# A change to a kernel

A Trainium2 kernel in Tile for eight cores. Each change is traced through the code before it is run; then its result is given, and at the end why.

## The inputs

From the reference program:

~~~python
D_MODEL = 1024
BATCH = 1
SEQ = 256
DEPTH = 2
GRID_W = 64
CTX_LEN = 256
N_MIXERS = 3
N_MOD = 6
EPS = 1e-6
S5_GROUP = 16
S5_GROUPS = D_MODEL // S5_GROUP
S5_STATE = 64
N_DIRS = 2
DT_MIN = 1e-3
DT_MAX = 1e-1
POOL_WINDOWS = (2, 4, 8, 16)
POOL_GROUPS = len(POOL_WINDOWS)
POOL_WIDTH = D_MODEL // POOL_GROUPS
FNET_GROUPS = 4
FNET_WIDTH = D_MODEL // FNET_GROUPS
D_FF = 2816
N_EXPERTS = 8
TOP_K = 2
D_FF_EXPERT = 3584
N_S5_LAYERS = (DEPTH - 1) // N_MIXERS + 1
N_POOL_LAYERS = (DEPTH - 2) // N_MIXERS + 1
N_FNET_LAYERS = (DEPTH - 3) // N_MIXERS + 1
N_DENSE_LAYERS = (DEPTH + 1) // 2
N_MOE_LAYERS = DEPTH // 2
kernel_name = "hybrid_s5_pool_fourier_moe_dit"
~~~

## The kernel

This version passes the check below. Parts that the changes do not touch are left out, as marked.

~~~python
import numpy as np
import ml_dtypes
import concourse.bass as bass
from concourse import mybir
DBG = None
BF = mybir.dt.bfloat16
F32 = mybir.dt.float32
ALU = mybir.AluOpType
# ... lines 9 to 15 stand in the diff
        "s5_lambda_re": g + (None,),
        "s5_lambda_im": g + (None,),
        "s5_log_step": g,
        "s5_b_re": g + (None, None),
        "s5_b_im": g + (None, None),
# ... lines 21 to 32 left out
def _consts():
    kk = np.concatenate([np.arange(9), [0.5], 8.0 * np.arange(64)]).astype(np.float32)
# ... lines 35 to 37 left out
    ident = np.eye(128)
    sel = np.zeros((128, 2, 64))
# ... lines 40 to 55 left out
    ones = np.ones((128, 128))
    bf = np.concatenate([ident, sel.reshape(128, 128)] + pools + [tri, ones], axis=1).astype(ml_dtypes.bfloat16)
    return np.ascontiguousarray(f32), np.ascontiguousarray(bf)
def kernel(tc, ins, outs):
    nc = tc.nc
    V, A, PL, T, SP = nc.vector, nc.scalar, nc.gpsimd, nc.tensor, nc.sync
    out = outs[0]
    dep = mybir.DependencyInfo(mybir.DependencyClass.Sync, mybir.DependencyReason.DATA)
    def after(i, m):
        tc.add_manual_dep(i.ins, m.ins.name, dep, reason="pace")
        return i
    def dump(name, ap):
        if DBG is None:
            return
        t = nc.dram_tensor("dbg_" + name, list(ap.shape), ap.dtype, kind="Internal")
        DBG[name] = "dbg_" + name
        SP.dma_start(out=t[:] if len(ap.shape) == 1 else t[:], in_=ap)
    pid_sp = SP.partition_id()
    pid_v = V.partition_id()
    cf_np, cb_np = _consts()
    cf_d = nc.inline_tensor(cf_np, name="cst_f32")
    cb_d = nc.inline_tensor(cb_np, name="cst_bf16")
# ... lines 78 to 84 left out
    ):
        def psa(shape=(128, 512), dt=F32):
            return PSA.tile(list(shape), dt, name="pa", tag="pa")
        def psb(shape=(128, 1024), dt=F32):
            return PSB.tile(list(shape), dt, name="pb", tag="pb")
        cur = {"A": 57344, "B": 114688, "G": 43008}
        def ralloc(reg, shape, dt, name):
            n = int(np.prod(shape[1:])) * (4 if dt == F32 else 2)
            t = R.tile(list(shape), dt, name=name, tag=name, offset=cur[reg])
            cur[reg] += (n + 31) // 32 * 32
            lim = {"A": 114688, "B": 172032, "G": 57344}[reg]
            assert cur[reg] <= lim, (name, cur[reg])
            return t
        def ct(shape, dt, name, off):
            return C.tile(list(shape), dt, name=name, tag=name, offset=off)
        def pt(shape, dt, name):
            return P.tile(list(shape), dt, name=name, tag=name)
# ... lines 102 to 104 left out
        cf = pt([128, 330], F32, "cf")
        cb = pt([128, 1024], BF, "cb")
        kk = cf[:, 0:74]
        iota = cf[:, 74:330]
        ident = cb[:, 0:128]
        sel = cb[:, 128:256].rearrange("p (s c) -> p s c", s=2)
        poolm = cb[:, 256:768].rearrange("p (w c) -> p w c", w=4)
# ... lines 112 to 129 stand in the diff
        SP.dma_start(out=wm[:, :, 1, :], in_=awv[0][:, :, bass.ds(pid_sp * 128 + 1024, 128)])
        rowt = pt([1, 3, 128], BF, "rowt")
# ... lines 132 to 167 stand in the diff
        V.scalar_tensor_tensor(sc2[:], sct[:], 1.0, ccol[:], ALU.add, ALU.mult)
        scb = pt([128, 8], BF, "scb")
        V.tensor_scalar(scb[:], sc2[:, 1, :], 0.5, None, ALU.mult)
        slhs = ralloc("G", [128, 8, 2, 64], BF, "slhs")
        for j in range(2):
            V.tensor_scalar(slhs[:, :, j, :], sc2[:, j, :].unsqueeze(2).to_broadcast([128, 8, 64]), 0.5, None, ALU.mult)
        lstb = ralloc("G", [8, 128], BF, "lstb")
# ... lines 175 to 182 left out
        lre, lim, dcol = lt[:, 0:8], lt[:, 8:16], lt[:, 24:32]
# ... lines 184 to 190 left out
        a_, yb = small(), small()
        V.tensor_tensor(a_, lre, step, ALU.mult)
        V.scalar_tensor_tensor(yb, lim, 1.0 / (2 * np.pi), step, ALU.mult, ALU.mult)
        th = small()
        A.activation(th, a_, ACTF.Tanh, scale=0.5)
        E = ralloc("G", [128, 8, 9], F32, "E")
        V.tensor_tensor(E[:], a_.unsqueeze(2).to_broadcast([128, 8, 9]), kk[:, 0:9].unsqueeze(1).to_broadcast([128, 8, 9]), ALU.mult)
        A.activation(E[:], E[:], ACTF.Exp)
        em1, t0 = small(), small()
# ... lines 200 to 224 stand in the diff
        V.scalar_tensor_tensor(nr, t1, -2.0, nr, ALU.mult, ALU.add)
        ni = PW[:, 1, :, 1]
        V.tensor_tensor(l2, lre, lre, ALU.mult)
        V.tensor_tensor(t1, lim, lim, ALU.mult)
        V.tensor_tensor(l2, l2, t1, ALU.add)
# ... lines 230 to 238 left out
        Bb = ralloc("G", [128, 2, 8, 16], BF, "Bb")
# ... lines 240 to 247 left out
        Bpad = ralloc("B", [128, 2, 8, 240], BF, "Bpad")
        PL.memset(Bpad[:], 0.0)
        PL.tensor_copy(Bpad[:, :, :, 112:128].rearrange("p a g h -> p (a g) h"), Bb[:].rearrange("p a g h -> p (a g) h"))
        Px = ralloc("A", [128, 2, 8, 9, 16], BF, "Px")
        A.activation(Px[:, 0].rearrange("p g k h -> p (g k) h"), PW[:, 0].rearrange("p g k -> p (g k)").unsqueeze(2).to_broadcast([128, 72, 16]), ACTF.Copy)
        A.activation(Px[:, 1].rearrange("p g k h -> p (g k) h"), PW[:, 1].rearrange("p g k -> p (g k)").unsqueeze(2).to_broadcast([128, 72, 16]), ACTF.Copy)
        m1 = ralloc("A", [128, 8, 9, 16], BF, "m1")
        m2 = ralloc("A", [128, 8, 9, 16], BF, "m2")
        Bp = ralloc("A", [128, 2, 8, 8, 16], BF, "Bp")
        def bx(t, n):
            return t.unsqueeze(2).to_broadcast([128, 8, n, 16])
        for i in range(2):
            V.tensor_tensor(m1[:, :, 0:8], Px[:, 0, :, 0:8], bx(Bb[:, i], 8), ALU.mult)
            V.tensor_tensor(m2[:, :, 0:8], Px[:, 1, :, 0:8], bx(Bb[:, 1 - i], 8), ALU.mult)
# ... lines 262 to 306 stand in the diff
            if s % 2 == 0:
                A.activation(sqs[:, 0, :], X[:, s, :], ACTF.Square, accum_out=ss0[:, s : s + 1])
            else:
                V.scalar_tensor_tensor(sqs[:, 1, :], X[:, s, :], 1.0, X[:, s, :], ALU.mult, ALU.mult, accum_out=ss0[:, s : s + 1])
        def rsq(dst, src, n, shape):
            V.tensor_scalar(dst, src, 1.0 / n, EPS, ALU.mult, ALU.add)
            PL.tensor_tensor(dst, dst, mhalf[:].to_broadcast(shape), ALU.pow)
# ... lines 314 to 326 left out
        for s in range(4):
            V.scalar_tensor_tensor(u[:, :, s, :], X[:, s, bass.ds(pid_v * 128, 128)].rearrange("p (g h) -> p g h", g=8), inv0[:, s : s + 1], modc[:, 1].rearrange("p (g h) -> p g h", g=8), ALU.mult, ALU.mult)
        V.tensor_tensor(u[:], u[:], modc[:, 2].rearrange("p (g h) -> p g h", g=8).unsqueeze(2).to_broadcast([128, 8, 4, 16]), ALU.add)
        xo = ralloc("G", [128, 4, 128], BF, "xo")
        V.tensor_copy(xo[:], X[:, :, bass.ds(pid_v * 128, 128)])
        xT = ct([128, 64, 4], F32, "xT", 7680)
        px = psa((128, 4, 64), BF)
# ... lines 334 to 339 stand in the diff
        V.tensor_copy(vc[:], pv[:])
        pa_ = psa((128, 12))
        for l in range(2):
            for t in range(6):
                for k in range(8):
# ... lines 345 to 350 stand in the diff
                inc = cc.remote_dma_broadcast_einops(dst, src, remote_sem=cc.sems[i], **kw)
                return cc.wait_inc(cc.sems[i], inc, acquire=[dst])
            ag(adag[:], adao[:], 0, "R p f -> S p R f")
            ada = pt([128, 2, 48], F32, "ada")
            for l in range(2):
                V.tensor_copy(ada[:, l].rearrange("p (r t) -> p r t", r=8), adag[:, :, 6 * l : 6 * l + 6])
# ... lines 357 to 367 left out
            wcols = pt([128, 3, 8], F32, "wcols")
            V.scalar_tensor_tensor(wcols[:, 0], ada[:, 0, 32:40], 1.0, vc[:, 8:16], ALU.add, ALU.mult)
            V.scalar_tensor_tensor(wcols[:, 1], ada[:, 1, 8:16], 1.0, vc[:, 0:8], ALU.add, ALU.mult)
            V.scalar_tensor_tensor(wcols[:, 2], ada[:, 1, 32:40], 1.0, vc[:, 16:24], ALU.add, ALU.mult)
            shb = pt([128, 2, 8], BF, "shb")
            V.tensor_copy(shb[:, 0], ada[:, 0, 24:32])
            V.tensor_copy(shb[:, 1], ada[:, 1, 24:32])
# ... lines 375 to 435 stand in the diff
            gt = ct([128, 256], BF, "gt", 16896)
            A.activation(gt[:], pg[:], ACTF.Tanh, bias=glubh[:], scale=0.5)
            gq = ct([128, 256], F32, "gq", 15872)
            V.scalar_tensor_tensor(gq[:], gt[:], 1.0, z[:].rearrange("p c t -> p (c t)"), ALU.add, ALU.mult)
            h1 = ct([128, 256], F32, "h1", 8704)
            V.scalar_tensor_tensor(h1[:], gq[:], gm0h[:], xT[:].rearrange("p c s -> p (c s)"), ALU.mult, ALU.add)
            h1b = ct([128, 256], BF, "h1b", 9728)
            V.tensor_copy(h1b[:], h1[:])
# ... lines 444 to 456 stand in the diff
            V.memset(bcol[:], 0.0)
            for i, wt in enumerate((wfg, wfu)):
                for f, (o, n) in enumerate(FT):
                    for k in range(8):
                        T.matmul(pbias[0:n, 3 * i + f : 3 * i + f + 1], wt[:, k, o : o + n], shb[:, 0, k : k + 1], start=(k == 0), stop=(k == 7))
            for f, (o, n) in enumerate(FT):
# ... lines 463 to 471 stand in the diff
            INV = ct([128, 256], F32, "INV", 14848)
            act = ct([128, 3, 256], BF, "act", 4096)
            ps_g = []
            for f, (o, n) in enumerate(FT):
                p2 = psa((128, 2, 256))
                for i, wt in enumerate((wfg, wfu)):
# ... lines 478 to 486 stand in the diff
                g1 = C.tile([128, 256], F32, name="g1_%d" % f, tag="g1_%d" % f, offset=5632)
                s1 = C.tile([128, 256], BF, name="s1_%d" % f, tag="s1_%d" % f, offset=6656)
                g2 = C.tile([128, 256], F32, name="g2_%d" % f, tag="g2_%d" % f, offset=7168)
                V.tensor_tensor(g1[0:n], p2[0:n, 0, :], INV[0:n], ALU.mult)
                A.activation(s1[0:n], g1[0:n], ACTF.Silu, bias=bcol[0:n, f : f + 1])
                V.tensor_tensor(g2[0:n], p2[0:n, 1, :], INV[0:n], ALU.mult)
                V.scalar_tensor_tensor(act[0:n, f], g2[0:n], bcol[0:n, 3 + f : 4 + f], s1[0:n], ALU.add, ALU.mult)
            ffo = ct([128, 8, 256], BF, "ffo", 10752)
            for m in range(4):
                p2 = psa((128, 2, 256))
# ... lines 497 to 507 left out
            for tt in range(2):
                ts_ = slice(128 * tt, 128 * tt + 128)
                T.matmul(ph2[:, tt], h1b[:, ts_], ident, start=True, stop=False)
                T.matmul(ph2[:, tt], h1l[:, ts_], ident, start=False, stop=False)
                for r in range(8):
                    T.matmul(ph2[:, tt], par[:, r, ts_], dg0[:], start=False, stop=(r == 7))
            h2o = ct([128, 2, 128], BF, "h2o", 5632)
# ... lines 515 to 521 stand in the diff
                for h in range(2):
                    pr_ = psa((128, 512))
                    for q in range(4):
                        k = 4 * h + q
                        gpt = P.tile([128, 128], BF, name="gpt", tag="gpt%d" % (k % 2))
                        V.tensor_scalar(gpt[:], ones, gp[:, v, k : k + 1], None, ALU.mult)
# ... lines 528 to 543 left out
            def inv_of(src, name, scr):
                ss = pt([128, 2], F32, "ss" + name)
                A.activation(scr[:, 0:1024], src[:, 0, :], ACTF.Square, accum_out=ss[:, 0:1])
                V.scalar_tensor_tensor(scr[:, 1024:2048], src[:, 1, :], 1.0, src[:, 1, :], ALU.mult, ALU.mult, accum_out=ss[:, 1:2])
                iv = pt([128, 2], F32, "iv" + name)
# ... lines 549 to 555 stand in the diff
            for tt in range(2):
                V.tensor_scalar(hn[:, tt], h2[:, tt], iv2[:, tt : tt + 1], None, ALU.mult)
            plt_ = ct([128, 8, 256], BF, "plt", 4096)
            for q in range(4):
                pp = psa((128, 2, 256))
# ... lines 561 to 567 left out
            h3 = ct([128, 2, 1024], BF, "h3", 15872)
# ... lines 569 to 595 left out
            selb = pt([128, 2], BF, "selb")
# ... lines 597 to 603 left out
            A.activation(rt[:, 2], rt[:, 1], ACTF.Tanh)
            V.tensor_scalar(rt[:, 2], rt[:, 2], 0.5, 0.5, ALU.mult, ALU.add)
            V.tensor_tensor(rt[:, 2], rt[:, 2], rt[:, 0], ALU.mult)
            V.tensor_tensor(rt[:, 3], rt[:, 0], iv3[:], ALU.mult)
            ppos = psa((128, 2))
            T.matmul(ppos[:, 0:1], tri, selb[:, 0:1], start=True, stop=True)
# ... lines 610 to 615 stand in the diff
                V.tensor_scalar(Pi[:, tt], iota, rt[:, 4, tt : tt + 1], rt[:, 3, tt : tt + 1], ALU.is_equal, ALU.mult)
# ... lines 617 to 684 stand in the diff
                    A.activation(mo[:, 2 * m : 2 * m + 2], p2[:], ACTF.Copy)
            dump("mo", mo[:])
            mp = RB0[:].rearrange("p (r t) -> p r t", r=8)
            ag(mp, mo[:], 5, "R p S f -> S p R f", rearr=True)
            ph4 = psa((128, 2, 128))
            for tt in range(2):
# ... lines 691 to 697 stand in the diff
            SP.dma_start(out=nf[:], in_=ins["norm_final"][:].partition_broadcast(128))
            scr4 = R.tile([128, 2048], BF, name="scr4", tag="scr4", offset=8192)
            iv4 = inv_of(h4, "4", scr4)
            for tt in range(2):
                o = R.tile([128, 1024], BF, name="o%d" % tt, tag="o%d" % tt, offset=16384 + 2048 * tt)
                V.scalar_tensor_tensor(o[:], h4[:, tt], iv4[:, tt : tt + 1], nf[:], ALU.mult, ALU.mult)
                SP.dma_start(out=out[0, 128 * tt : 128 * tt + 128, :], in_=o[:])
~~~

## The check

Each version is built for the chip and then run in the instruction-level simulator with its race detector on. The run must end, and the outputs must be finite and agree with the reference within bounds. A version can fail by a data race, a semaphore race, a deadlock, NaN or inf, wrong values, a read of memory that it has not written, or a refusal by the build. The simulator fills memory that was never written with NaN and refuses most reads of bytes that still belong to an earlier tile. Tile gives a tile its slot at its first write; tiles of one tag take their slots in the order in which the code first writes them, while other ready work may be reordered; a deadlock over slots is found when the kernel is built.

## Change 1, to the kernel above

~~~diff
--- before.py
+++ after.py
@@ -9,7 +9,6 @@
 ACTF = mybir.ActivationFunctionType
 S3 = ("core_a", "core_b", "hbm")
 EPS = 1e-6
-CAP = 128
 def input_shard_spec():
     g = (None, None, S3)
     return {
@@ -112,18 +111,25 @@
         tri = cb[:, 768:896]
         ones = cb[:, 896:1024]
         ccol = pt([128, 2, 8], BF, "ccol")
-        SP.dma_start(out=ccol[:, 0, :], in_=ins["c_ctx"][:].rearrange("(p k) -> p k", k=8))
-        SP.dma_start(out=ccol[:, 1, :], in_=ins["c"][0].rearrange("(p k) -> p k", k=8))
         lam = ralloc("G", [8, 2, 128], BF, "lam")
         lst = pt([8, 2], BF, "lst")
+        SP.dma_start(out=lst[:], in_=ins["s5_log_step"][0].rearrange("d g -> g d"))
         SP.dma_start(out=lam[:, 0, :].rearrange("g (d p) -> g d p", d=2), in_=ins["s5_lambda_re"][0].rearrange("d g p -> g d p"))
         SP.dma_start(out=lam[:, 1, :].rearrange("g (d p) -> g d p", d=2), in_=ins["s5_lambda_im"][0].rearrange("d g p -> g d p"))
-        SP.dma_start(out=lst[:], in_=ins["s5_log_step"][0].rearrange("d g -> g d"))
-        SP.dma_start(out=cb[:], in_=cb_d[:])
-        SP.dma_start(out=cf[:], in_=cf_d[:])
+        A.dma_start(out=cb[:, 0:128], in_=cb_d[:, 0:128])
+        A.dma_start(out=cf[:, 0:74], in_=cf_d[:, 0:74])
+        dsb = pt([8, 16], BF, "dsb")
+        SP.dma_start(out=dsb[:], in_=ins["s5_d"][0].rearrange("(g h) -> g h", g=8))
+        A.dma_start(out=ccol[:, 0, :], in_=ins["c_ctx"][:].rearrange("(p k) -> p k", k=8))
+        A.dma_start(out=ccol[:, 1, :], in_=ins["c"][0].rearrange("(p k) -> p k", k=8))
         X = ralloc("B", [128, 4, 1024], BF, "X")
         SP.dma_start(out=X[0:64], in_=ins["ctx"][0].rearrange("(p s) n -> p s n", s=4))
         SP.dma_start(out=X[64:128], in_=ins["x"][0].rearrange("(p s) n -> p s n", s=4))
+        Bsb = ralloc("G", [128, 2, 8, 16], BF, "Bsb")
+        Csb = ralloc("G", [128, 2, 128], BF, "Csb")
+        for d in range(2):
+            for i, n in enumerate(("s5_b_re", "s5_b_im")):
+                SP.dma_start(out=Bsb[64 * d : 64 * d + 64, i], in_=ins[n][0, d].rearrange("g p h -> p g h"))
         wm = ralloc("A", [128, 8, 2, 128], BF, "wm")
         awv = [ins["ada_w"][l].rearrange("(p k) n -> p k n", k=8) for l in range(2)]
         SP.dma_start(out=wm[:, :, 0, :], in_=awv[0][:, :, bass.ds(pid_sp * 128, 128)])
@@ -132,36 +138,61 @@
         SP.dma_start(out=rowt[:, 0, :], in_=ins["ada_b"][0:1, bass.ds(pid_sp * 128, 128)])
         SP.dma_start(out=rowt[:, 1, :], in_=ins["ada_b"][0:1, bass.ds(pid_sp * 128 + 1024, 128)])
         SP.dma_start(out=rowt[:, 2, :], in_=ins["norm_mix"][0:1, bass.ds(pid_sp * 128, 128)])
-        Bsb = ralloc("G", [128, 2, 8, 16], BF, "Bsb")
-        Csb = ralloc("G", [128, 2, 128], BF, "Csb")
-        for d in range(2):
-            for i, n in enumerate(("s5_b_re", "s5_b_im")):
-                SP.dma_start(out=Bsb[64 * d : 64 * d + 64, i], in_=ins[n][0, d].rearrange("g p h -> p g h"))
         for i, n in enumerate(("s5_c_re", "s5_c_im")):
             for d in range(2):
                 SP.dma_start(out=Csb[:, i, 64 * d : 64 * d + 64], in_=ins[n][0, d].rearrange("g h p -> (g h) p"))
-        dsb = pt([8, 16], BF, "dsb")
-        SP.dma_start(out=dsb[:], in_=ins["s5_d"][0].rearrange("(g h) -> g h", g=8))
+        A.dma_start(out=cb[:, 128:1024], in_=cb_d[:, 128:1024])
+        awb = ralloc("A", [128, 2, 8, 768], BF, "awb")
+        for l in range(2):
+            for h in range(2):
+                SP.dma_start(out=awb[:, l, 4 * h : 4 * h + 4], in_=awv[l][:, 4 * h : 4 * h + 4, bass.ds(pid_sp * 768, 768)])
         vr = ralloc("G", [53, 128], BF, "vr")
+        for l in range(2):
+            SP.dma_start(out=vr[41 + 6 * l : 47 + 6 * l], in_=ins["ada_b"][l, bass.ds(pid_sp * 768, 768)].rearrange("(t p) -> t p", p=128))
         SP.dma_start(out=vr[0:8], in_=ins["norm_mix"][1].rearrange("(k p) -> k p", p=128))
         SP.dma_start(out=vr[8:24], in_=ins["norm_ffn"][:].rearrange("l (k p) -> (l k) p", p=128))
         SP.dma_start(out=vr[24:32], in_=ins["pool_b"][0].rearrange("(k p) -> k p", p=128))
         SP.dma_start(out=vr[32:40], in_=ins["pool_scale"][0].rearrange("(k p) -> k p", p=128))
         SP.dma_start(out=vr[40:41], in_=ins["s5_glu_b"][:])
-        for l in range(2):
-            SP.dma_start(out=vr[41 + 6 * l : 47 + 6 * l], in_=ins["ada_b"][l, bass.ds(pid_sp * 768, 768)].rearrange("(t p) -> t p", p=128))
-        awb = ralloc("A", [128, 2, 8, 768], BF, "awb")
-        for l in range(2):
-            for h in range(2):
-                SP.dma_start(out=awb[:, l, 4 * h : 4 * h + 4], in_=awv[l][:, 4 * h : 4 * h + 4, bass.ds(pid_sp * 768, 768)])
         gluw = ct([128, 8, 128], BF, "gluw", 5632)
         SP.dma_start(out=gluw[:], in_=ins["s5_glu_w"][0].rearrange("(k p) n -> p k n", p=128))
+        wfg = ralloc("B", [128, 8, 352], BF, "wfg")
+        wfu = ralloc("B", [128, 8, 352], BF, "wfu")
+        wfd = ralloc("B", [128, 3, 1024], BF, "wfd")
+        SP.dma_start(out=wfg[:], in_=ins["ffn_w_gate"][0].rearrange("(k p) n -> p k n", p=128))
+        SP.dma_start(out=wfu[:], in_=ins["ffn_w_up"][0].rearrange("(k p) n -> p k n", p=128))
+        SP.dma_start(out=wfd[:, 0:2], in_=ins["ffn_w_down"][0, 0:256].rearrange("(k p) n -> p k n", p=128))
+        SP.dma_start(out=wfd[0:96, 2], in_=ins["ffn_w_down"][0, 256:352])
         poolw = pt([128, 8, 256], BF, "poolw")
         SP.dma_start(out=poolw[:], in_=ins["pool_w"][0].rearrange("g (k p) n -> p (g k) n", p=128))
         r9f = pt([128, 8, 9], BF, "r9f")
         SP.dma_start(out=r9f[:, :, 0:8], in_=ins["moe_router"][0].rearrange("(k p) e -> p k e", p=128))
+        SP.dma_start(out=cf[:, 74:330], in_=cf_d[:, 74:330])
+        gsrc = ins["moe_w_gate"][0, 0].rearrange("(k p) n -> p k n", p=128)
+        usrc = ins["moe_w_up"][0, 0].rearrange("(k p) n -> p k n", p=128)
+        dsrc = ins["moe_w_down"][0, 0].rearrange("(f p) n -> p f n", p=128)
+        wg, wu, wd = [None] * 4, [None] * 4, [None] * 4
+        def load_gu(i, up, m=None):
+            wl, src, base, nm = (wu, usrc, 57344, "wu%d") if up else (wg, gsrc, 0, "wg%d")
+            t = R.tile([128, 8, 896], BF, name=nm % i, tag=nm % i, offset=base + 14336 * i)
+            for h in range(2):
+                d_ = SP.dma_start(out=t[:, 4 * h : 4 * h + 4], in_=src[:, 4 * h : 4 * h + 4, 896 * i : 896 * i + 896])
+                if m is not None:
+                    after(d_, m)
+            wl[i] = t
+        def load_d(i, m=None):
+            t = R.tile([128, 7, 1024], BF, name="wd%d" % i, tag="wd%d" % i, offset=114688 + 14336 * i)
+            for a_, b_ in ((0, 4), (4, 7)):
+                d_ = SP.dma_start(out=t[:, a_:b_], in_=dsrc[:, 7 * i + a_ : 7 * i + b_, :])
+                if m is not None:
+                    after(d_, m)
+            wd[i] = t
+        load_gu(0, False)
+        load_gu(1, False)
         mhalf = pt([128, 1], F32, "mhalf")
         V.memset(mhalf[:], -0.5)
+        onef = pt([128, 128], F32, "onef")
+        V.memset(onef[:], 1.0)
         sct = pt([128, 2, 8], F32, "sct")
         A.activation(sct[:], ccol[:], ACTF.Tanh, scale=0.5)
         sc2 = pt([128, 2, 8], F32, "sc2")
@@ -200,25 +231,24 @@
         V.tensor_scalar(t0, th, -1.0, 1.0, ALU.mult, ALU.add)
         V.reciprocal(t0, t0)
         V.scalar_tensor_tensor(em1, th, 2.0, t0, ALU.mult, ALU.mult)
-        ph = ralloc("A", [128, 2, 8, 74], F32, "ph")
-        pr = ralloc("A", [128, 2, 8, 74], F32, "pr")
-        V.tensor_tensor(ph[:, 0], yb.unsqueeze(2).to_broadcast([128, 8, 74]), kk.unsqueeze(1).to_broadcast([128, 8, 74]), ALU.mult)
-        V.tensor_scalar(ph[:, 1], ph[:, 0], 0.25, None, ALU.add)
         MG = 12582912.0
-        V.tensor_scalar(pr[:], ph[:], MG, -MG, ALU.add, ALU.add)
-        V.tensor_tensor(ph[:], ph[:], pr[:], ALU.subtract)
         TPI = 6.283185
+        ph = ralloc("A", [128, 2, 8, 64], F32, "ph")
+        pr = ralloc("A", [128, 2, 8, 64], F32, "pr")
+        phs = ralloc("G", [128, 2, 8, 10], F32, "phs")
+        prs = ralloc("G", [128, 2, 8, 10], F32, "prs")
+        def phase(E_, ph_, pr_, k0, k1):
+            n = k1 - k0
+            E_.tensor_tensor(ph_[:, 0], yb.unsqueeze(2).to_broadcast([128, 8, n]), kk[:, k0:k1].unsqueeze(1).to_broadcast([128, 8, n]), ALU.mult)
+            E_.tensor_scalar(ph_[:, 1], ph_[:, 0], 0.25, None, ALU.add)
+            E_.tensor_scalar(pr_[:], ph_[:], MG, -MG, ALU.add, ALU.add)
+            E_.tensor_tensor(ph_[:], ph_[:], pr_[:], ALU.subtract)
+        phase(V, phs, prs, 0, 10)
         tr = ralloc("G", [128, 2, 8, 10], F32, "tr")
-        A.activation(tr[:].rearrange("p a g k -> p (a g) k"), ph[:, :, :, 0:10].rearrange("p a g k -> p (a g) k"), ACTF.Sin, scale=TPI)
-        rot = ct([128, 2, 8, 64], BF, "rot", 0)
-        A.activation(rot[:].rearrange("p a g k -> p (a g) k"), ph[:, :, :, 10:74].rearrange("p a g k -> p (a g) k"), ACTF.Sin, scale=TPI)
-        rs_, rc_ = rot[:, 0], rot[:, 1]
+        A.activation(tr[:].rearrange("p a g k -> p (a g k)"), phs[:].rearrange("p a g k -> p (a g k)"), ACTF.Sin, scale=TPI)
         PW = ralloc("G", [128, 2, 8, 9], F32, "PW")
         V.tensor_tensor(PW[:, 0], E[:], tr[:, 1, :, 0:9], ALU.mult)
         V.tensor_tensor(PW[:, 1], E[:], tr[:, 0, :, 0:9], ALU.mult)
-        Asc = ct([128, 8, 64], F32, "Asc", 2048)
-        PL.tensor_copy(Asc[:], E[:, :, 8:9].to_broadcast([128, 8, 64]))
-        PL.memset(Asc[:, :, 0:1], 0.0)
         nr, t1, t2, l2, kr, ki = small(), small(), small(), small(), small(), small()
         V.tensor_tensor(nr, em1, tr[:, 1, :, 1], ALU.mult)
         V.tensor_tensor(t1, tr[:, 0, :, 9], tr[:, 0, :, 9], ALU.mult)
@@ -262,45 +292,13 @@
             op = ALU.subtract if i == 0 else ALU.add
             V.tensor_tensor(Bp[0:64, i, :, ::-1, :], m1[0:64, :, 0:8], m2[0:64, :, 0:8], op)
             V.tensor_tensor(Bp[64:128, i], m1[64:128, :, 0:8], m2[64:128, :, 0:8], op)
-        Ct = ralloc("G", [128, 2, 8, 16], BF, "Ct")
-        pc = psa((128, 256), BF)
-        for i in range(2):
-            T.transpose(pc[:, 128 * i : 128 * i + 128], Csb[:, i, :], ident)
-        V.tensor_copy(Ct[:].rearrange("p a g h -> p (a g h)"), pc[:])
-        CC = ralloc("B", [128, 2, 8, 17, 16], BF, "CC")
-        PL.memset(CC[0:64, :, :, 0:8, :], 0.0)
-        PL.memset(CC[64:128, :, :, 9:17, :], 0.0)
-        for i in range(2):
-            V.tensor_tensor(m1[:], Px[:, 0], bx(Ct[:, i], 9), ALU.mult)
-            V.tensor_tensor(m2[:], Px[:, 1], bx(Ct[:, 1 - i], 9), ALU.mult)
-            for d in range(2):
-                sl = slice(64 * d, 64 * d + 64)
-                o = CC[sl, i, :, 8:17, :] if d == 0 else CC[sl, i, :, 8::-1, :]
-                V.tensor_tensor(o, m1[sl], m2[sl], ALU.subtract if i == 0 else ALU.add)
-        CY = ralloc("B", [128, 2, 8, 8, 16], BF, "CY")
-        for i in range(2):
-            A.activation(CY[0:64, i], CC[0:64, i, :, 9:17, :], ACTF.Copy)
-            A.activation(CY[64:128, i], CC[64:128, i, :, 0:8, :], ACTF.Copy)
         BpT = ralloc("B", [128, 8, 2, 128], BF, "BpT")
         for q in range(2):
             pb = psb((128, 4, 2, 128), BF)
             for g in range(4):
                 for i in range(2):
                     T.transpose(pb[:, g, i, :], Bp[:, i, 4 * q + g].rearrange("p k h -> p (k h)"), ident)
-            V.tensor_copy(BpT[:, 4 * q : 4 * q + 4].rearrange("p g i c -> p (g i c)"), pb[:].rearrange("p g i c -> p (g i c)"))
-        Bpn = Bpad
-        V.tensor_scalar(Bpad[:, 1, :, 112:128], Bb[:, 1], -1.0, None, ALU.mult)
-        Tg = ralloc("B", [128, 8, 128], BF, "Tg")
-        for q in range(2):
-            pT = psa((128, 4, 128))
-            for g in range(4):
-                n = 0
-                for s in range(8):
-                    for i in range(2):
-                        T.matmul(pT[:, g, :], Bpn[:, i, 4 * q + g, 112 - 16 * s : 240 - 16 * s], CC[:, i, 4 * q + g, 8 - s : 16 - s, :], start=(n == 0), stop=(n == 15))
-                        n += 1
-            for g in range(4):
-                V.scalar_tensor_tensor(Tg[:, 4 * q + g, :], ident, dcol[:, 4 * q + g : 4 * q + g + 1], pT[:, g, :], ALU.mult, ALU.add)
+            A.activation(BpT[:, 4 * q : 4 * q + 4].rearrange("p g i c -> p (g i c)"), pb[:].rearrange("p g i c -> p (g i c)"), ACTF.Copy)
         sqs = ralloc("B", [128, 2, 1024], BF, "sqs")
         ss0 = pt([128, 4], F32, "ss0")
         for s in range(4):
@@ -334,6 +332,73 @@
         for s in range(4):
             T.transpose(px[:, s, :], xo[64:128, s, :], ident[64:128, 64:128])
         V.tensor_copy(xT[:], px[:].rearrange("p s c -> p c s"))
+        rot = ct([128, 2, 8, 64], BF, "rot", 0)
+        phase(PL, ph, pr, 10, 74)
+        A.activation(rot[:].rearrange("p a g k -> p (a g k)"), ph[:].rearrange("p a g k -> p (a g k)"), ACTF.Sin, scale=TPI)
+        rs_, rc_ = rot[:, 0], rot[:, 1]
+        Asc = ct([128, 8, 64], F32, "Asc", 2048)
+        PL.tensor_copy(Asc[:], E[:, :, 8:9].to_broadcast([128, 8, 64]))
+        PL.memset(Asc[:, :, 0:1], 0.0)
+        U = ct([128, 8, 64], BF, "U", 4096)
+        pu = psa((128, 8, 64))
+        for g in range(8):
+            for sh in range(2):
+                T.matmul(pu[64 * sh : 64 * sh + 64, g, :], u[:, g].rearrange("p s h -> p (s h)"), sel[:, sh, :], start=True, stop=True)
+        V.tensor_copy(U[:], pu[:])
+        dump("U", U[:])
+        end_a = cur["A"]
+        cur["A"] = 57344 + 28672
+        Ssb = ralloc("A", [128, 2, 512], BF, "Ssb")
+        w = ralloc("A", [128, 2, 512], BF, "w")
+        tm = ralloc("A", [128, 4, 512], BF, "tm")
+        cur["A"] = end_a
+        G = ralloc("A", [128, 2, 8, 64], BF, "G")
+        H = ralloc("A", [128, 2, 8, 32], BF, "H")
+        ysb = ralloc("A", [32, 8, 8, 16], BF, "ysb")
+        for i in range(2):
+            pS = psa((128, 8, 64))
+            for g in range(8):
+                T.matmul(pS[0:64, g, :], BpT[:, g, i, 0:64], U[:, g, :], start=True, stop=True)
+                ur = U[:, g, :].rearrange("p (b c) -> p b c", b=2)[:, :, ::-1]
+                T.matmul(pS[64:128, g, :], BpT[:, g, i, 64:128], ur, start=True, stop=True)
+            A.activation(Ssb[:, i], pS[:].rearrange("p g c -> p (g c)"), ACTF.Copy)
+        rsf, rcf = rs_.rearrange("p g c -> p (g c)"), rc_.rearrange("p g c -> p (g c)")
+        V.tensor_tensor(tm[:, 0], Ssb[:, 0], rcf, ALU.mult)
+        V.tensor_tensor(tm[:, 1], Ssb[:, 1], rsf, ALU.mult)
+        V.tensor_tensor(w[:, 0], tm[:, 0], tm[:, 1], ALU.add)
+        V.tensor_tensor(tm[:, 2], Ssb[:, 1], rcf, ALU.mult)
+        V.tensor_tensor(tm[:, 3], Ssb[:, 0], rsf, ALU.mult)
+        V.tensor_tensor(w[:, 1], tm[:, 2], tm[:, 3], ALU.subtract)
+        for i in range(2):
+            V.tensor_tensor_scan(G[:, i].rearrange("p g c -> p (g c)"), Asc[:].rearrange("p g c -> p (g c)"), w[:, i], 0.0, ALU.mult, ALU.add)
+        tm2 = tm[:].rearrange("p a (g c) -> p a g c", g=8)[:, :, :, 0:32]
+        V.tensor_tensor(tm2[:, 0], G[:, 0, :, 31:63], rc_[:, :, 31:63], ALU.mult)
+        V.tensor_tensor(tm2[:, 1], G[:, 1, :, 31:63], rs_[:, :, 31:63], ALU.mult)
+        V.tensor_tensor(tm2[:, 2], G[:, 0, :, 31:63], rs_[:, :, 31:63], ALU.mult)
+        V.tensor_tensor(tm2[:, 3], G[:, 1, :, 31:63], rc_[:, :, 31:63], ALU.mult)
+        V.tensor_tensor(H[0:64, 0], tm2[0:64, 0], tm2[0:64, 1], ALU.subtract)
+        V.tensor_tensor(H[64:128, 0, :, ::-1], tm2[64:128, 0], tm2[64:128, 1], ALU.subtract)
+        V.scalar_tensor_tensor(H[0:64, 1], tm2[0:64, 2], -1.0, tm2[0:64, 3], ALU.mult, ALU.subtract)
+        V.scalar_tensor_tensor(H[64:128, 1, :, ::-1], tm2[64:128, 2], -1.0, tm2[64:128, 3], ALU.mult, ALU.subtract)
+        Ct = ralloc("G", [128, 2, 8, 16], BF, "Ct")
+        pc = psa((128, 256), BF)
+        for i in range(2):
+            T.transpose(pc[:, 128 * i : 128 * i + 128], Csb[:, i, :], ident)
+        V.tensor_copy(Ct[:].rearrange("p a g h -> p (a g h)"), pc[:])
+        CC = ralloc("B", [128, 2, 8, 17, 16], BF, "CC")
+        PL.memset(CC[0:64, :, :, 0:8, :], 0.0)
+        PL.memset(CC[64:128, :, :, 9:17, :], 0.0)
+        for i in range(2):
+            V.tensor_tensor(m1[:], Px[:, 0], bx(Ct[:, i], 9), ALU.mult)
+            V.tensor_tensor(m2[:], Px[:, 1], bx(Ct[:, 1 - i], 9), ALU.mult)
+            for d in range(2):
+                sl = slice(64 * d, 64 * d + 64)
+                o = CC[sl, i, :, 8:17, :] if d == 0 else CC[sl, i, :, 8::-1, :]
+                V.tensor_tensor(o, m1[sl], m2[sl], ALU.subtract if i == 0 else ALU.add)
+        CY = ralloc("B", [128, 2, 8, 8, 16], BF, "CY")
+        for i in range(2):
+            A.activation(CY[0:64, i], CC[0:64, i, :, 9:17, :], ACTF.Copy)
+            A.activation(CY[64:128, i], CC[64:128, i, :, 0:8, :], ACTF.Copy)
         pv = psa((128, 53), BF)
         T.transpose(pv[:], vr[:], ident[0:53, 0:53])
         vc = pt([128, 53], F32, "vc")
@@ -345,6 +410,33 @@
                     T.matmul(pa_[:, 6 * l + t : 6 * l + t + 1], awb[:, l, k, 128 * t : 128 * t + 128], scb[:, k : k + 1], start=(k == 0), stop=(k == 7))
         adao = pt([128, 12], F32, "adao")
         V.tensor_tensor(adao[:], pa_[:], vc[:, 41:53], ALU.add)
+        Bpn = Bpad
+        V.tensor_scalar(Bpad[:, 1, :, 112:128], Bb[:, 1], -1.0, None, ALU.mult)
+        Tg = ralloc("B", [128, 8, 128], BF, "Tg")
+        for q in range(2):
+            pT = psa((128, 4, 128))
+            for g in range(4):
+                n = 0
+                for s in range(8):
+                    for i in range(2):
+                        T.matmul(pT[:, g, :], Bpn[:, i, 4 * q + g, 112 - 16 * s : 240 - 16 * s], CC[:, i, 4 * q + g, 8 - s : 16 - s, :], start=(n == 0), stop=(n == 15))
+                        n += 1
+            for g in range(4):
+                V.scalar_tensor_tensor(Tg[:, 4 * q + g, :], ident, dcol[:, 4 * q + g : 4 * q + g + 1], pT[:, g, :], ALU.mult, ALU.add)
+        pY = psb((32, 8, 128))
+        for g in range(8):
+            T.matmul(pY[:, g, :], U[:, g, 32:64], Tg[:, g, :], start=True, stop=False)
+            for i in range(2):
+                T.matmul(pY[:, g, :], H[:, i, g, :], CY[:, i, g].rearrange("p t h -> p (t h)"), start=False, stop=(i == 1))
+        yv = ysb[:].rearrange("c t g h -> c g t h")
+        V.tensor_copy(yv[:, 0:4], pY[:, 0:4, :].rearrange("c g (t h) -> c g t h", t=8))
+        A.activation(yv[:, 4:8], pY[:, 4:8, :].rearrange("c g (t h) -> c g t h", t=8), ACTF.Copy)
+        pz = psa((128, 8, 32), BF)
+        for t in range(8):
+            T.transpose(pz[:, t, :], ysb[:, t].rearrange("c g h -> c (g h)"), ident[0:32, 0:32])
+        z = ct([128, 32, 8], BF, "z", 5120)
+        A.activation(z[:], pz[:].rearrange("p t c -> p c t"), ACTF.Gelu_apprx_tanh)
+        dump("z", z[:])
         with tc.collective(replica_groups=[list(range(8))], shared_outs=[RB0[:], RB1[:], adag[:]], sems=7) as cc:
             def ag(dst, src, i, pat, rearr=False):
                 kw = {"rearrange": pat} if rearr else {"repeat": pat}
@@ -375,61 +467,8 @@
             gp = pt([128, 2, 8], F32, "gp")
             V.tensor_tensor(gp[:, 0], ada[:, 1, 16:24], vc[:, 32:40], ALU.mult)
             V.tensor_tensor(gp[:, 1], gp[:, 0], vc[:, 24:32], ALU.mult)
-            U = ct([128, 8, 64], BF, "U", 4096)
-            pu = psa((128, 8, 64))
-            for g in range(8):
-                for sh in range(2):
-                    T.matmul(pu[64 * sh : 64 * sh + 64, g, :], u[:, g].rearrange("p s h -> p (s h)"), sel[:, sh, :], start=True, stop=True)
-            V.tensor_copy(U[:], pu[:])
-            dump("U", U[:])
-            cur["A"] = 57344 + 28672
-            Ssb = ralloc("A", [128, 2, 512], BF, "Ssb")
-            w = ralloc("A", [128, 2, 512], BF, "w")
-            tm = ralloc("A", [128, 4, 512], BF, "tm")
-            G = ralloc("A", [128, 2, 8, 64], BF, "G")
-            H = ralloc("A", [128, 2, 8, 32], BF, "H")
-            ysb = ralloc("A", [32, 8, 8, 16], BF, "ysb")
-            for i in range(2):
-                pS = psa((128, 8, 64))
-                for g in range(8):
-                    T.matmul(pS[0:64, g, :], BpT[:, g, i, 0:64], U[:, g, :], start=True, stop=True)
-                    ur = U[:, g, :].rearrange("p (b c) -> p b c", b=2)[:, :, ::-1]
-                    T.matmul(pS[64:128, g, :], BpT[:, g, i, 64:128], ur, start=True, stop=True)
-                A.activation(Ssb[:, i], pS[:].rearrange("p g c -> p (g c)"), ACTF.Copy)
-            rsf, rcf = rs_.rearrange("p g c -> p (g c)"), rc_.rearrange("p g c -> p (g c)")
-            V.tensor_tensor(tm[:, 0], Ssb[:, 0], rcf, ALU.mult)
-            V.tensor_tensor(tm[:, 1], Ssb[:, 1], rsf, ALU.mult)
-            V.tensor_tensor(w[:, 0], tm[:, 0], tm[:, 1], ALU.add)
-            V.tensor_tensor(tm[:, 2], Ssb[:, 1], rcf, ALU.mult)
-            V.tensor_tensor(tm[:, 3], Ssb[:, 0], rsf, ALU.mult)
-            V.tensor_tensor(w[:, 1], tm[:, 2], tm[:, 3], ALU.subtract)
-            for i in range(2):
-                V.tensor_tensor_scan(G[:, i].rearrange("p g c -> p (g c)"), Asc[:].rearrange("p g c -> p (g c)"), w[:, i], 0.0, ALU.mult, ALU.add)
-            tm2 = tm[:].rearrange("p a (g c) -> p a g c", g=8)[:, :, :, 0:32]
-            V.tensor_tensor(tm2[:, 0], G[:, 0, :, 31:63], rc_[:, :, 31:63], ALU.mult)
-            V.tensor_tensor(tm2[:, 1], G[:, 1, :, 31:63], rs_[:, :, 31:63], ALU.mult)
-            V.tensor_tensor(tm2[:, 2], G[:, 0, :, 31:63], rs_[:, :, 31:63], ALU.mult)
-            V.tensor_tensor(tm2[:, 3], G[:, 1, :, 31:63], rc_[:, :, 31:63], ALU.mult)
-            V.tensor_tensor(H[0:64, 0], tm2[0:64, 0], tm2[0:64, 1], ALU.subtract)
-            V.tensor_tensor(H[64:128, 0, :, ::-1], tm2[64:128, 0], tm2[64:128, 1], ALU.subtract)
-            V.scalar_tensor_tensor(H[0:64, 1], tm2[0:64, 2], -1.0, tm2[0:64, 3], ALU.mult, ALU.subtract)
-            V.scalar_tensor_tensor(H[64:128, 1, :, ::-1], tm2[64:128, 2], -1.0, tm2[64:128, 3], ALU.mult, ALU.subtract)
-            pY = psb((32, 8, 128))
-            for g in range(8):
-                T.matmul(pY[:, g, :], U[:, g, 32:64], Tg[:, g, :], start=True, stop=False)
-                for i in range(2):
-                    T.matmul(pY[:, g, :], H[:, i, g, :], CY[:, i, g].rearrange("p t h -> p (t h)"), start=False, stop=(i == 1))
-            yv = ysb[:].rearrange("c t g h -> c g t h")
-            V.tensor_copy(yv[:, 0:4], pY[:, 0:4, :].rearrange("c g (t h) -> c g t h", t=8))
-            A.activation(yv[:, 4:8], pY[:, 4:8, :].rearrange("c g (t h) -> c g t h", t=8), ACTF.Copy)
-            pz = psa((128, 8, 32), BF)
-            for t in range(8):
-                T.transpose(pz[:, t, :], ysb[:, t].rearrange("c g h -> c (g h)"), ident[0:32, 0:32])
-            z = ct([128, 32, 8], BF, "z", 5120)
-            A.activation(z[:], pz[:].rearrange("p t c -> p c t"), ACTF.Gelu_apprx_tanh)
-            dump("z", z[:])
             zall = RB0[:].rearrange("p (r t) -> p r t", r=8)
-            ag(zall, z[:].rearrange("p c t -> p (c t)"), 1, "R p f -> S p R f")
+            w1 = ag(zall, z[:].rearrange("p c t -> p (c t)"), 1, "R p f -> S p R f")
             pg = psa((128, 256))
             for k in range(8):
                 T.matmul(pg[:], gluw[:, k, :], zall[:, k, :], start=(k == 0), stop=(k == 7))
@@ -444,13 +483,6 @@
             h1l = ct([128, 256], BF, "h1l", 10240)
             V.tensor_tensor(h1l[:], h1[:], h1b[:], ALU.subtract)
             dump("h1", h1[:])
-            wfg = ralloc("B", [128, 8, 352], BF, "wfg")
-            wfu = ralloc("B", [128, 8, 352], BF, "wfu")
-            wfd = ralloc("B", [128, 3, 1024], BF, "wfd")
-            SP.dma_start(out=wfg[:], in_=ins["ffn_w_gate"][0].rearrange("(k p) n -> p k n", p=128))
-            SP.dma_start(out=wfu[:], in_=ins["ffn_w_up"][0].rearrange("(k p) n -> p k n", p=128))
-            SP.dma_start(out=wfd[:, 0:2], in_=ins["ffn_w_down"][0, 0:256].rearrange("(k p) n -> p k n", p=128))
-            SP.dma_start(out=wfd[0:96, 2], in_=ins["ffn_w_down"][0, 256:352])
             FT = [(0, 128), (128, 128), (256, 96)]
             pbias = psa((128, 6))
             bcol = pt([128, 6], F32, "bcol")
@@ -463,9 +495,12 @@
                 V.tensor_copy(bcol[0:n, f::3], pbias[0:n, f::3])
             for k in range(8):
                 V.tensor_scalar(wfg[:, k], wfg[:, k], wcols[:, 0, k : k + 1], None, ALU.mult)
-                PL.tensor_scalar(wfu[:, k], wfu[:, k], wcols[:, 0, k : k + 1], None, ALU.mult)
+                A.activation(wfu[:, k], wfu[:, k], ACTF.Copy, scale=wcols[:, 0, k : k + 1])
             hall = RB1[:].rearrange("p (r t) -> p r t", r=8)
-            ag(hall, h1b[:], 2, "R p f -> S p R f")
+            w2 = ag(hall, h1b[:], 2, "R p f -> S p R f")
+            load_gu(2, False, w2)
+            load_gu(3, False, w2)
+            load_gu(0, True, w2)
             sq = ct([128, 8, 256], BF, "sq", 0)
             V.tensor_tensor(sq[:], hall, hall, ALU.mult)
             pss = psa((128, 256))
@@ -478,9 +513,18 @@
                     for k in range(8):
                         T.matmul(p2[0:n, i, :], wt[:, k, o : o + n], hall[:, k, :], start=(k == 0), stop=(k == 7))
                 if f == 0:
-                    for k in range(8):
-                        T.matmul(pss[:], ones, sq[:, k, :], start=(k == 0), stop=(k == 7))
-                    rsq(INV[:], pss[:], 1024, [128, 256])
+                    for tt in range(2):
+                        for k in range(8):
+                            T.matmul(pss[:, tt : tt + 1], sq[:, k, 128 * tt : 128 * tt + 128], ones[:, 0:1], start=(k == 0), stop=(k == 7))
+                    ivf = pt([128, 2], F32, "ivf")
+                    rsq(ivf[:], pss[:, 0:2], 1024, [128, 2])
+                    dgi = ct([128, 2, 128], F32, "dgi", 15872)
+                    for tt in range(2):
+                        V.tensor_scalar(dgi[:, tt], ident, ivf[:, tt : tt + 1], None, ALU.mult)
+                    pin = psa((128, 256))
+                    for tt in range(2):
+                        T.matmul(pin[:, 128 * tt : 128 * tt + 128], onef[:], dgi[:, tt], start=True, stop=True)
+                    A.activation(INV[:], pin[:], ACTF.Copy)
                 ps_g.append(p2)
             for f, (o, n) in enumerate(FT):
                 p2 = ps_g[f]
@@ -515,7 +559,12 @@
             V.tensor_copy(h2o[:], ph2[:])
             h2 = RB1[:].rearrange("p (t c) -> p t c", t=2)
             h2r = RB1[:].rearrange("p (t r c) -> p t r c", t=2, r=8)
-            ag(h2r, h2o[:], 4, "R p t f -> S p t R f")
+            w4 = ag(h2r, h2o[:], 4, "R p t f -> S p t R f")
+            load_gu(1, True, w4)
+            load_gu(2, True, w4)
+            load_gu(3, True, w4)
+            for i in range(4):
+                load_d(i, w4)
             gpr = ct([128, 1024], F32, "gpr", 0)
             gbr = ct([128, 1024], BF, "gbr", 8192)
             for v in range(2):
@@ -549,7 +598,7 @@
                 rsq(iv[:], ss[:], 1024, [128, 2])
                 return iv
             hb = ct([128, 2, 1024], BF, "hb", 10752)
-            PL.tensor_tensor(hb[:], h2, gbr[:].unsqueeze(1).to_broadcast([128, 2, 1024]), ALU.add)
+            V.tensor_tensor(hb[:], h2, gbr[:].unsqueeze(1).to_broadcast([128, 2, 1024]), ALU.add)
             scr2 = ct([128, 2048], BF, "scr2", 15872)
             iv2 = inv_of(h2, "2", scr2)
             hn = ct([128, 2, 1024], BF, "hn", 0)
@@ -610,6 +659,25 @@
             T.matmul(ppos[:, 1:2], tri, selb[:, 1:2], start=True, stop=False)
             T.matmul(ppos[:, 1:2], ones, selb[:, 0:1], start=False, stop=True)
             V.tensor_copy(rt[:, 4], ppos[:])
+            pn = psa((128, 2))
+            T.matmul(pn[:, 0:1], ones, selb[:, 0:1], start=True, stop=False)
+            T.matmul(pn[:, 0:1], ones, selb[:, 1:2], start=False, stop=True)
+            nf_ = pt([128, 2], F32, "nf_")
+            ni_ = pt([128, 2], mybir.dt.int32, "ni_")
+            V.tensor_scalar(nf_[:, 0:1], pn[:, 0:1], 1.0, None, ALU.max)
+            V.tensor_scalar(nf_[:, 1:2], pn[:, 0:1], 128.5, 511.0, ALU.is_ge, ALU.mult)
+            V.tensor_scalar(nf_[:, 1:2], nf_[:, 1:2], 1.0, None, ALU.add)
+            V.tensor_copy(ni_[:], nf_[:])
+            rn1 = T.value_load(ni_[0:1, 0:1], min_val=1, max_val=256)
+            rn2 = T.value_load(ni_[0:1, 1:2], min_val=1, max_val=512)
+            sr1, sr2 = T.shape_register(0), T.shape_register(1)
+            mv1 = T.move_shape([sr1], [[(1, rn1)]])
+            mv2 = T.move_shape([sr2], [[(1, rn2)]])
+            ndep = mybir.DependencyInfo(mybir.DependencyClass.NoSync, mybir.DependencyReason.DATA)
+            def dmm(o, l, r_, sr, mv, **kw):
+                i_ = T.matmul(o.shape_from_register(sr), l, r_.shape_from_register(sr), **kw)
+                tc.add_manual_dep(i_.ins, mv.ins.name, ndep, reason="shape")
+                return i_
             Pi = ct([128, 2, 256], BF, "Pi", 6144)
             Pw = ct([128, 2, 256], BF, "Pw", 7168)
             for tt in range(2):
@@ -617,68 +685,55 @@
             for tt in range(2):
                 V.tensor_scalar(Pw[:, tt], iota, rt[:, 4, tt : tt + 1], rt[:, 2, tt : tt + 1], ALU.is_equal, ALU.mult)
             dump("lg", lg[:])
-            wg, wu, wd = [], [], []
-            gsrc = ins["moe_w_gate"][0, 0].rearrange("(k p) n -> p k n", p=128)
-            usrc = ins["moe_w_up"][0, 0].rearrange("(k p) n -> p k n", p=128)
-            dsrc = ins["moe_w_down"][0, 0].rearrange("(f p) n -> p f n", p=128)
-            for i in range(4):
-                t = R.tile([128, 8, 896], BF, name="wg%d" % i, tag="wg%d" % i, offset=14336 * i)
-                SP.dma_start(out=t[:], in_=gsrc[:, :, 896 * i : 896 * i + 896])
-                wg.append(t)
-            for i in range(4):
-                t = R.tile([128, 8, 896], BF, name="wu%d" % i, tag="wu%d" % i, offset=57344 + 14336 * i)
-                SP.dma_start(out=t[:], in_=usrc[:, :, 896 * i : 896 * i + 896])
-                wu.append(t)
-            for i in range(4):
-                t = R.tile([128, 7, 1024], BF, name="wd%d" % i, tag="wd%d" % i, offset=114688 + 14336 * i)
-                SP.dma_start(out=t[:], in_=dsrc[:, 7 * i : 7 * i + 7, :])
-                wd.append(t)
-            ysum = []
-            pco = None
-            ybs, pwts = [], []
-            for ps in range(2):
-                cs = slice(CAP * ps, CAP * ps + CAP)
-                xs = ct([128, 8, CAP], BF, "xs%d" % ps, 4096)
-                for q in range(2):
-                    pxs = psa((128, 4, CAP))
-                    for j in range(4):
-                        k = 4 * q + j
-                        for tt in range(2):
-                            T.matmul(pxs[:, j], h3[:, tt, 128 * k : 128 * k + 128], Pi[:, tt, cs], start=(tt == 0), stop=(tt == 1))
-                    for j in range(4):
-                        k = 4 * q + j
-                        V.tensor_scalar(xs[:, k], pxs[:, j], wcols[:, 2, k : k + 1], ada[:, 1, 24 + k : 25 + k], ALU.mult, ALU.add)
-                pwt = ct([128, 256], BF, "pwt%d" % ps, 2048 + 4096 * 0 + (512 * ps))
-                ppw = psa((128, 256), BF)
+            h3o = ct([128, 2, 128], BF, "h3o", 19456)
+            V.tensor_copy(h3o[:], h3[:, :, bass.ds(pid_v * 128, 128)])
+            pgs = [psa((128, 2, 256)) for _ in range(4)]
+            py2 = psb((128, 1024))
+            for t_ in pgs:
+                V.memset(t_[:], 0.0)
+            V.memset(py2[:], 0.0)
+            xs = ct([128, 8, 256], BF, "xs", 0)
+            for q in range(4):
+                for j in range(2):
+                    k = 2 * q + j
+                    for tt in range(2):
+                        dmm(pgs[q][:, j], h3[:, tt, 128 * k : 128 * k + 128], Pi[:, tt], sr1, mv1, start=(tt == 0), stop=(tt == 1))
+                    if j == 0:
+                        V.tensor_scalar(xs[:, k], pgs[q][:, j], wcols[:, 2, k : k + 1], ada[:, 1, 24 + k : 25 + k], ALU.mult, ALU.add)
+                    else:
+                        A.activation(xs[:, k], pgs[q][:, j], ACTF.Identity, scale=wcols[:, 2, k : k + 1], bias=ada[:, 1, 24 + k : 25 + k])
+            pwt = ct([128, 2, 256], BF, "pwt", 18432)
+            ppw = psb((128, 2, 256), BF)
+            for sl_ in range(2):
                 for tt in range(2):
-                    T.transpose(ppw[0:CAP, 128 * tt : 128 * tt + 128], Pw[:, tt, cs], ident)
-                V.tensor_copy(pwt[0:CAP], ppw[0:CAP])
-                am = ct([128, 28, CAP], BF, "am%d" % ps, 8192)
-                for b in range(7):
-                    pgt = psa((128, 4, CAP))
-                    put = psa((128, 4, CAP))
-                    for pp_, wl in ((pgt, wg), (put, wu)):
-                        for j in range(4):
-                            f = 4 * b + j
-                            for k in range(8):
-                                T.matmul(pp_[:, j], wl[f // 7][:, k, 128 * (f % 7) : 128 * (f % 7) + 128], xs[:, k], start=(k == 0), stop=(k == 7))
-                    A.activation(am[:, 4 * b : 4 * b + 4], pgt[:], ACTF.Silu)
-                    V.tensor_tensor(am[:, 4 * b : 4 * b + 4], am[:, 4 * b : 4 * b + 4], put[:], ALU.mult)
-                py = psb((128, 1024))
-                for hh in range(2):
-                    for f in range(28):
-                        T.matmul(py[0:CAP, 512 * hh : 512 * hh + 512], am[:, f], wd[f // 7][:, f % 7, 512 * hh : 512 * hh + 512], start=(f == 0), stop=(f == 27))
-                yb_ = ct([128, 1024], BF, "yb%d" % ps, 0 if ps == 0 else 6144)
-                V.tensor_copy(yb_[0:CAP, 0:512], py[0:CAP, 0:512])
-                A.activation(yb_[0:CAP, 512:1024], py[0:CAP, 512:1024], ACTF.Copy)
-                ybs.append(yb_)
-                pwts.append(pwt)
+                    T.transpose(ppw[:, sl_, 128 * tt : 128 * tt + 128], Pw[:, tt, 128 * sl_ : 128 * sl_ + 128], ident)
+            V.tensor_copy(pwt[:], ppw[:])
+            am = ct([128, 28, 256], BF, "am", 4096)
+            for b in range(14):
+                pgt, put = pgs[2 * (b % 2)], pgs[2 * (b % 2) + 1]
+                for pp_, wl in ((pgt, wg), (put, wu)):
+                    for j in range(2):
+                        f = 2 * b + j
+                        for k in range(8):
+                            dmm(pp_[:, j], wl[f // 7][:, k, 128 * (f % 7) : 128 * (f % 7) + 128], xs[:, k], sr1, mv1, start=(k == 0), stop=(k == 7))
+                A.activation(am[:, 2 * b : 2 * b + 2], pgt[:], ACTF.Silu)
+                V.tensor_tensor(am[:, 2 * b : 2 * b + 2], am[:, 2 * b : 2 * b + 2], put[:], ALU.mult)
+            py = psb((128, 1024))
+            yb_ = ct([128, 2, 1024], BF, "yb", 0)
+            for hh in range(2):
+                hs = slice(512 * hh, 512 * hh + 512)
+                for f in range(28):
+                    T.matmul(py[:, hs], am[:, f, 0:128], wd[f // 7][:, f % 7, hs], start=(f == 0), stop=(f == 27))
+                for f in range(28):
+                    dmm(py2[:, hs], am[:, f, 128:256], wd[f // 7][:, f % 7, hs], sr2, mv2, start=(f == 0), stop=(f == 27))
+                V.tensor_copy(yb_[:, 0, hs], py[:, hs])
+                A.activation(yb_[:, 1, hs], py2[:, hs], ACTF.Copy)
             mo = R.tile([128, 8, 256], BF, name="mo", tag="mo", offset=0)
             for m in range(4):
                 p2 = psa((128, 2, 256))
                 for j in range(2):
-                    for ps in range(2):
-                        T.matmul(p2[:, j], ybs[ps][0:CAP, 128 * (2 * m + j) : 128 * (2 * m + j) + 128], pwts[ps][0:CAP], start=(ps == 0), stop=(ps == 1))
+                    for sl_ in range(2):
+                        T.matmul(p2[:, j], yb_[:, sl_, 128 * (2 * m + j) : 128 * (2 * m + j) + 128], pwt[:, sl_], start=(sl_ == 0), stop=(sl_ == 1))
                 if m % 2 == 0:
                     V.tensor_copy(mo[:, 2 * m : 2 * m + 2], p2[:])
                 else:
@@ -691,7 +746,7 @@
                 for r in range(8):
                     T.matmul(ph4[:, tt], mp[:, r, 128 * tt : 128 * tt + 128], dg1[:], start=(r == 0), stop=(r == 7))
             h4o = R.tile([128, 2, 128], BF, name="h4o", tag="h4o", offset=4096)
-            V.tensor_tensor(h4o[:], ph4[:], h3[:, :, bass.ds(pid_v * 128, 128)], ALU.add)
+            V.tensor_tensor(h4o[:], ph4[:], h3o[:], ALU.add)
             h4 = RB1[:].rearrange("p (t c) -> p t c", t=2)
             ag(RB1[:].rearrange("p (t r c) -> p t r c", t=2, r=8), h4o[:], 6, "R p t f -> S p t R f")
             nf = R.tile([128, 1024], BF, name="nf", tag="nf", offset=57344)
~~~

### Trace

1. The diff, in order.
- `CAP` is removed.
- Input DMAs are reordered and split over SP and ACT. `cb` is loaded as 0:128 then 128:1024, and `cf` as 0:74 then 74:330.
- `Bsb`, `Csb`, `awb`, `wfg`, `wfu`, `wfd` are allocated earlier in regions G, A and B. `load_gu` and `load_d` are added, and wg0 and wg1 load early. `onef` is new.
- The phase computation is split into `phs`/`prs` (G) and `ph`/`pr` (A, on GpSimd).
- The S5 block moves ahead of the collective; `pY` and `z` move with it, and `CC`, `CY` and `Tg` now come after its `H`. `cur["A"]` is saved and restored.
- `ag` results are kept as w1, w2, w4, and w2 and w4 pace the weight loads.
- `wfu` scaling moves to ACT. INV is rebuilt through `ivf`, `dgi` and `pin`. `hb` moves to VectorE.
- MoE: counts `pn`, `nf_`, `ni_`, registers, `dmm`, `h3o` at C offset 19456, `pgs`, `py2`, `xs` at 0, `pwt` at 18432, `am` at 4096, `yb` at 0.
- The residual reads `h3o` instead of `h3`.

2. `CAP`: every printed use sits in the removed MoE block. No printed line still names it, so this closes.

3. Split constants. `ident` is `cb[:, 0:128]`, written by the first ACT load. `kk` is `cf[:, 0:74]`, also early. `sel`, `tri`, `ones` lie in 128:1024 and `iota` in 74:330; each load precedes in code the first printed reader (`pu` for `sel`, `Pi` for `iota`). Tile derives the waits from the accesses. All bytes 0:1024 and 0:330 are covered.

4. Region B, 114688 to 172032, 57344 bytes. X 8192, wfg 5632, wfu 5632, wfd 6144 make 25600. Bpad 7680 gives 33280; BpT 4096 gives 37376; sqs 4096 gives 41472; CC 8704 gives 50176; CY 4096 gives 54272; Tg 2048 gives 56320. That leaves 1024 bytes, and the tile set equals the old one, only ordered differently. It fits.

5. Region A, from 57344. wm ends at 61440, awb (24576) at 86016, ph (4096) at 90112, pr at 94208, Px (4608) at 98816, m1 at 101120, m2 at 103424, Bp at 107520. Then `cur["A"] = 57344 + 28672` is 86016: Ssb to 88064, w to 90112, tm to 94208. That is exactly the span of ph and pr, whose last reader is the Sin activation into `rot`, earlier in code. After the restore, G ends at 109568, H at 110592, ysb at 112640. The limit is 114688, so 2048 bytes remain for any tile in the omitted lines; the printed lines fit. Region G gains phs and prs, 1280 bytes in all.

6. Paced weight loads. wg0 and wg1 occupy 0 to 28672, below region G. wg3 at 43008 to 57344 covers G, after w2; no printed reader of a G tile comes later. wu0 at 57344 to 71680 covers wm and part of awb, whose last matmuls feed `adao`. wu1 to wu3 and wd0 to wd3 cover the rest of A and B after w4; wfd's products have been gathered through `par` by then. Can the SP queue block on w2 or w4? Those increments come from gathers whose inputs precede them in code, and no later SP load feeds them. Closed on the printed lines.

7. GpSimd phase: `yb`, `kk`, `ph`, `pr` are SBUF operands, so the Trainium skill's ban on GpSimd touching PSUM is not met. `wfu` on ACT uses a per-partition scale in SBUF, which is legal.

8. INV. `pss[:, tt]` gets column sums per token with tokens on partitions; `rsq` gives `ivf`; `dgi` is a diagonal; `onef` times `dgi` broadcasts it over partitions. The result is INV[p, t], as before. `dgi` at 15872 to 16896 takes gq's bytes; gq's last reader is h1. Psa tiles in order are pss, p2 of f=0, pin, then p2 of f=1 and f=2; pss frees after rsq, so four slots would suffice. The pool's size stands in left-out lines.

9. Dynamic shapes: do unwritten PSUM columns reach a reader? `pgs` and `py2` are memset before any `dmm`, so columns past the count hold finite values. `Pw` zeroes unselected tokens in the final product. `py2` and `ppw` are two psb tiles alive at once, then `py` takes ppw's slot after `pwt` is copied; the PSB buffer count is not printed. Closed as far as the printed lines go.

10. The C offsets of the MoE tiles, in bytes per partition. xs: 8·256·2 = 4096, so 0 to 4096. am: 28·256·2 = 14336, so 4096 to 18432. pwt: 2·256·2 = 1024, so 18432 to 19456. h3o: 2·128·2 = 512, so 19456 to 19968. These pack end to end. But `h3 = ct([128, 2, 1024], BF, "h3", 15872)` is 2·1024·2 = 4096 bytes, so 15872 to 19968. Which of the new tiles meet a living h3?

11. am overlaps h3 in 15872 to 18432. Its first write is after the `xs` matmuls, the last printed readers of h3, so it waits for the release and goes on. pwt overlaps in 18432 to 19456, also first written after the xs loop. Likewise Pi (6144) and Pw (7168) lie under am, but both are consumed earlier. These three close.

12. h3o overlaps h3 in 19456 to 19968, and its first write is `V.tensor_copy(h3o[:], h3[:, :, bass.ds(pid_v * 128, 128)])`. That instruction reads h3 while needing h3's bytes as its own slot. h3o gets its slot at this write, which requires h3's release. The release depends on all of h3's accessors: this copy is one of them, and the 8·2 `dmm(pgs[q][:, j], h3[:, tt, ...], Pi[:, tt], ...)` matmuls after it are others. For q=0, j=0, tt=0 the matmul reads h3 columns 0 to 127 and comes later in code than the copy.

13. Could the release come earlier? Reordering cannot help. Even with every matmul run first, the copy stays both the reader that holds h3 and the writer that waits for it. Is the unit of overlap finer than the tile? The `ct` offset puts 512 bytes inside h3's last 512 (tt=1, columns 768 to 1023), and the matmuls for k=6 and 7 still read them. No offset rule separates the two.

14. Weighing: the other places close on the printed lines, with the pool counts and region A's slack unseen. The h3o copy waits on its own completion on every schedule. It is a cycle over slots, found while the kernel is built, before any simulated read could see overwritten bytes. The forecast is a deadlock.

Verdict before the run: it deadlocks (chance of passing: 4 in 100).

### Result

The version deadlocked.

~~~text
concourse.bass_interp.DeadlockException: Deadlock detected!
Tile nf_1986 (needed by I-1987, InstDMACopy from kernel.py::753) is waiting for a slot of tag 'nf' (without tag= or offset=, a tile's tag is its name) of pool 'R' (bufs=1); live tiles on the bytes of that tag's free slots: wu0_852.
Tile h3o_1299 (needed by I-1300, InstTensorCopy from kernel.py::689) is waiting for a slot of tag 'h3o' (without tag= or offset=, a tile's tag is its name) of pool 'C' (bufs=1); live tiles on the bytes of that tag's free slots: h3_1172.
Tile pwt_1336 (needed by I-1342, InstTensorCopy from kernel.py::710) is waiting for a slot of tag 'pwt' (without tag= or offset=, a tile's tag is its name) of pool 'C' (bufs=1); live tiles on the bytes of that tag's free slots: h3_1172.
Tile am_1343 (needed by I-1376, InstActivation from kernel.py::719) is waiting for a slot of tag 'am' (without tag= or offset=, a tile's tag is its name) of pool 'C' (bufs=1); live tiles on the bytes of that tag's free slots: h3_1172.
If tiles on the same bytes must be live at the same time, give one of them other bytes, for example with offset= or a larger ring window.
Core 0, ins I-1377, InstTensorTensor from kernel.py::720 deadlocked waiting for instruction I-1376, InstActivation from kernel.py::719 to complete in instruction I-1377
Core 0, ins I-1411, InstTensorTensor from kernel.py::720 deadlocked waiting for instruction I-1410, InstActivation from kernel.py::719 to complete in instruction I-1411
Core 0, ins I-1412, InstMatmult from kernel.py::678 deadlocked waiting for instruction I-1376, InstActivation from kernel.py::719 to complete in instruction I-1412
Core 0, ins I-1413, InstMatmult from kernel.py::678 deadlocked waiting for instruction I-1376, InstActivation from kernel.py::719 to complete in instruction I-1413
Core 0, ins I-1413, InstMatmult from kernel.py::678 deadlocked waiting for instruction I-1412, InstMatmult from kernel.py::678 to start in instruction I-1413
[cut]
~~~

## Trying a fix

Step 12 found it: `h3o_1299`, needed by I-1300 (line 689), waits for `h3_1172`, which that copy reads. `pwt_1336`, `am_1343` and, likely downstream, `nf_1986` on `wu0_852` follow; the message is cut. `h3o` needs 512 bytes outside `h3`; finished `onef` has exactly those.

~~~diff
--- before.py
+++ after.py
@@ -686,5 +686,5 @@
                 V.tensor_scalar(Pw[:, tt], iota, rt[:, 4, tt : tt + 1], rt[:, 2, tt : tt + 1], ALU.is_equal, ALU.mult)
             dump("lg", lg[:])
-            h3o = ct([128, 2, 128], BF, "h3o", 19456)
+            h3o = P.tile([128, 2, 128], BF, name="h3o", tag="onef")
             V.tensor_copy(h3o[:], h3[:, :, bass.ds(pid_v * 128, 128)])
             pgs = [psa((128, 2, 256)) for _ in range(4)]
~~~

`onef` is read only by the two `pin` matmuls, so its slot frees before `h3o` without needing `h3`'s release. Both tiles take 512 bytes, so pool P does not grow. `h3` then ends with the `xs` matmuls, and `pwt` and `am` can start. The message shows no PSUM wait for `ppw`. The risk left is the first full run of the register-shaped matmuls, the paced loads and the moved S5 block, which the deadlock may have hidden. Chance of passing: 80 in 100.

The patched version passed the check.

The pass confirms that `h3o` in `onef`'s slot removes the wait and that `pwt`, `am` and `nf` needed no edit of their own. That no left-out line reads `onef` later rested on lines that are not printed; the pass bears it out as far as the check goes. The simulator's run shows nothing of a chip. The patch cures the fault: `h3o` still saves the columns, and `h3` can end before `am`. It gives up no part of the change; its added order, after the two `pin` matmuls, already follows from the data. The printed code shows no other place to mend.

## Why change 1 failed

The rule that decides the case is how Tile gives out slots, which the message bears out: a tile gets its slot at its first write, and that slot must not lie on bytes of a tile still live. A first write that also reads the tile on those bytes can therefore never start.

In the earlier passing kernel no `h3o` existed: `h4o` read `h3` directly, and `am` ended at 8192 + 7168 = 15360, below it.

On a chip. The build stops while the instructions are being ordered, so no program exists and nothing reaches a chip.

The trace in hindsight. Step 12 decided it, and step 13 rightly closed reordering as a way out. Step 11's closing of `am` and `pwt` holds on the condition that `h3` is released, and the patched version leaves both where they were. Step 8 lists the `psa` tiles in the order of their calls; slots go by first write, which puts `p2` of f=0 before `pss`, and four slots still suffice. Step 5 names the Sin activation as the last reader of `ph` and `pr`; it reads only `ph`, and the last reader of `pr` is the subtract before it, so the reuse of their bytes still closes. Steps 8 and 9 left the PSUM pool counts open, and steps 5 and 6 rested partly on left-out lines. The patched version leaves those parts of the code unchanged, so its pass settles these doubts as far as the check goes.

To carry over. When a change saves a slice of a live tile into a new tile at a fixed offset, compare the byte ranges of both: if they overlap, the copy waits for the release of the tile that it reads.
